# A change to a kernel

A Trainium2 kernel in raw Bass. Each change is traced through the code before it is run; then its result is given, and at the end why.

## The inputs

From the reference program:

~~~python
D_MODEL = 1024
BATCH = 1
SEQ = 512
DEPTH = 2
DEC_BATCH = 8
DEC_SEQ = 8
PAST_LEN = 2048
PAGE_SIZE = 128
N_HEADS = D_MODEL // 64
QK_NOPE = 64
QK_ROPE = 32
V_HEAD = 64
KV_LORA = D_MODEL // 4
Q_LORA = 3 * D_MODEL // 4
LATENT = KV_LORA + QK_ROPE
ROPE_THETA = 10000.0
ATTN_SCALE = (QK_NOPE + QK_ROPE) ** -0.5
Q_BLOCK = 128
D_POOL = D_MODEL
POOL_WINDOWS = (2, 4, 8, 16)
N_POOL_GROUPS = 4
POOL_GW = D_POOL // N_POOL_GROUPS
POOL_CTX = 15
D_FF = ((8 * D_MODEL // 3 + 127) // 128) * 128
CONV_W = 3
N_IN = Q_LORA + KV_LORA + QK_ROPE + D_POOL + 2 * D_MODEL
EPS = 1e-6
kernel_name = 'hybrid_pool_mla_convffn_decoder_step'
_drawn_inputs = setup_inputs
def setup_inputs(seed: int = 0) -> dict:
    key = jax.random.key(seed)
    ks = iter(list(jax.random.split(key, 32)))
    def nrm(shape, scale=1.0):
        return jax.random.normal(next(ks), shape, jnp.float32) * scale
    def gain(shape):
        return 1.0 + nrm(shape, 0.01)
    n_pages = PAST_LEN // PAGE_SIZE
    n_used = DEC_BATCH * n_pages
    n_phys = n_used + n_used // 4
    return {
        'x_prompt': nrm((BATCH, SEQ, D_MODEL)),
        'x_sample': nrm((DEC_BATCH, DEC_SEQ, D_MODEL)),
        'cache_latent': nrm((DEPTH, n_phys, PAGE_SIZE, LATENT)),
        'state_pool': nrm((DEPTH, DEC_BATCH, POOL_CTX, D_POOL)),
        'state_conv': nrm((DEPTH, DEC_BATCH, CONV_W - 1, 2 * D_FF)),
        'page_table': jax.random.permutation(next(ks), n_phys)[:n_used].reshape(DEC_BATCH, n_pages).astype(jnp.int32),
        'c_prompt': nrm((BATCH, D_MODEL)),
        'c_sample': nrm((DEC_BATCH, D_MODEL)),
        'w_ada': nrm((DEPTH, D_MODEL, 6 * D_MODEL), 0.5 * D_MODEL ** -0.5),
        'b_ada': nrm((DEPTH, 6 * D_MODEL), 0.01),
        'g_attn': gain((DEPTH, D_MODEL)),
        'w_in': nrm((DEPTH, D_MODEL, N_IN), D_MODEL ** -0.5),
        'g_q': gain((DEPTH, Q_LORA)),
        'w_uq': nrm((DEPTH, Q_LORA, N_HEADS * (QK_NOPE + QK_ROPE)), Q_LORA ** -0.5),
        'g_kv': gain((DEPTH, KV_LORA)),
        'w_uk': nrm((DEPTH, KV_LORA, N_HEADS, QK_NOPE), KV_LORA ** -0.5),
        'w_uv': nrm((DEPTH, KV_LORA, N_HEADS, V_HEAD), KV_LORA ** -0.5),
        'w_pool': nrm((DEPTH, N_POOL_GROUPS, POOL_GW, POOL_GW), POOL_GW ** -0.5),
        'pool_scale': gain((DEPTH, D_POOL)),
        'w_out': nrm((DEPTH, D_MODEL, D_MODEL), D_MODEL ** -0.5),
        'g_ffn': gain((DEPTH, D_MODEL)),
        'w_up': nrm((DEPTH, D_MODEL, 2 * D_FF), D_MODEL ** -0.5),
        'w_conv': nrm((DEPTH, CONV_W, 2 * D_FF), CONV_W ** -0.5),
        'b_conv': nrm((DEPTH, 2 * D_FF), 0.01),
        'w_down': nrm((DEPTH, D_FF, D_MODEL), D_FF ** -0.5),
        'g_final': gain((D_MODEL,)),
    }
def setup_inputs(seed=0):
    import zlib
    import numpy as np
    out = dict(_drawn_inputs(seed))
    spreads = {}
    factors = {'cache_latent': 4.098,
     'b_ada': 3.213,
     'g_attn': 5.98,
     'g_q': 27.622,
     'g_kv': 27.04,
     'pool_scale': 24.2,
     'g_ffn': 19.848,
     'b_conv': 22.733,
     'g_final': 30.28}
    for name, (base, spread) in spreads.items():
        noise = np.random.default_rng([zlib.crc32(name.encode()), seed]).standard_normal(out[name].shape)
        drawn = base * np.exp(spread * noise) if base else spread * noise
        out[name] = jnp.asarray(drawn.astype(out[name].dtype))
    for name, factor in factors.items():
        out[name] = (out[name] * factor).astype(out[name].dtype)
    return out
~~~

## The kernel

This version passes the check below. Parts that the changes do not touch are left out, as marked.

~~~python
import numpy as np
import concourse.bass as bass
from concourse import mybir
F32 = mybir.dt.float32
F32R = mybir.dt.float32r
I32 = mybir.dt.int32
ALU = mybir.AluOpType
ACT = mybir.ActivationFunctionType
AX = mybir.AxisListType
D = 1024
DEPTH = 2
TP, NB, NS = 512, 8, 8
TS = NB * NS
T = TP + TS
# ... lines 15 to 17 left out
NH, DN, DR, DV = 16, 64, 32, 64
KVL, QL = 256, 768
LAT = KVL + DR
SCALE = float((DN + DR) ** -0.5)
# ... lines 22 to 25 left out
KD, KQ, KF = D // 128, QL // 128, DF // 128
KC = KVL // 128
# ... lines 28 to 31 left out
NC = 1 + NB
# ... lines 33 to 36 left out
P_GA, P_GF, P_PS, P_BA, P_GQ, P_GK, P_ALL = 0, 8, 16, 24, 72, 78, 80
class Signal:
    def __init__(self, sem, per_layer, ahead=0):
        self.sem, self.per_layer, self.ahead = sem, per_layer, ahead
    def at(self, l, k):
        return l * self.per_layer + (k + self.ahead)
def build(nc, A, O):
# ... lines 44 to 51 left out
    raw_at = place[0]
# ... lines 53 to 58 left out
    causal = keep("causal", [128, 128])
# ... lines 60 to 70 left out
    softm = keep("softm", [128, 48])
    tab = keep("tab", [1, NB * NPG], I32)
    work = place[0]
# ... lines 74 to 76 left out
    arena = place[0]
    def at(name, shape, off, dt=F32):
        return nc.alloc_sbuf_tensor_at(name, shape, dt, offset=off)
    B = T * 4
# ... lines 81 to 98 left out
    krope = at("krope", [DR, T], a)
    a += B
    q_at = a
    qn = at("qn", [128, KD, T], a)
    qr = at("qr", [128, 4, T], a + KD * B)
    a += 12 * B
    end_at = a
# ... lines 106 to 110 left out
    ada_first = at("ada_first", [128, 2 * KD, D], arena + 2 * KD * B)
    ada_ring = [at(f"ada_ring{i}", [128, D], o) for i, o in enumerate((y0_at, y0_at + 4096, q_at + 18432, q_at + 22528))]
    ada_next = at("ada_next", [128, 3, D], arena + 22528)
    ada_rows = at("ada_rows", [128, 256], q_at + 26624)
    next_rows = at("next_rows", [128, 256], arena + 22528 + 3 * 4096)
# ... lines 116 to 118 left out
    win = at("win", [128, 2, UE], work)
    win2 = [None] + [at(f"win2_{g}", [128, 2, UE], o) for g, o in enumerate((cq_at, cq_at + 4 * B, cq_at + 8 * B), 1)]
    kv_sum = at("kv_sum", [128, 2, T], end_at + 2 * B)
# ... lines 122 to 126 left out
    gate_b = at("gate_b", [128, KD, T], cq_at)
    kn = at("kn", [128, KD, TP], arena)
    wukT = at("wukT", [128, KD, KVL], arena + 16384)
    qlat = at("qlat", [128, KC, NB, NH, NS], arena + 24576)
    qrs = at("qrs", [128, NB, NH, NS], arena + 32768)
    vn = at("vn", [128, 4, NH * DV], cq_at + KD * B)
# ... lines 133 to 141 stand in the diff
    sc = at("sc", [128, PAST + TS], end_at)
    pT = at("pT", [128, NPG + 1, 128], work)
    wuv = at("wuv", [128, KC, NH * DV], q_at)
    olatT = at("olatT", [128, KC, NH, NB, NS], q_at + 8192)
    olat = at("olat", [128, KVL], q_at + 16384)
    newk = at("newk", [TS, KVL], q_at + 16384 + 1024)
    newsc = at("newsc", [128, TS], end_at + (PAST + TS) * 4)
    a = arena + 2 * KD * B
# ... lines 150 to 153 left out
    conv = [[at("conv00", [128, ZE], a), at("conv01", [128, ZE], a + ZB)], [at("conv10", [128, ZE], work + 2 * ZB), None]]
# ... lines 155 to 159 left out
    zext = at("zext", [128, 2, ZE], work)
    conv_rows = at("conv_rows", [2 * NC, 2 * DF], arena)
    rows_in = at("rows_in", [128, 5, D], arena)
    c_rows = at("c_rows", [NC, D], arena + 20480)
    gf_rows = at("gf_rows", [KD, 128], arena + 28672)
    yT = at("yT", [128, KD, T], arena)
    y_rows = at("y_rows", [128, 2, D], arena + KD * B)
    PS = nc.alloc_psum_tensor("PS", [128, 8, 512], F32)
    def signal(name, per_layer=0, ahead=0):
        return Signal(nc.alloc_semaphore(name), per_layer, ahead)
# ... lines 170 to 177 left out
    N_TILE = dict(qkv=10, u=8, uq=12, pool=8, g=16, uk=8, uv=4, out=8, up=44, down=8)
    full = {k: signal(f"full_{k}", N_TILE[k]) for k in ("pool", "uk", "uv")}
# ... lines 180 to 196 left out
    cqn, ckvn = signal("cqn", 1), signal("ckvn", 1)
    lat_T, lat_ev, lat_out = signal("lat_T", 5), signal("lat_ev", 5), signal("lat_out", 32)
# ... lines 199 to 207 stand in the diff
    newk_T, newk_ev = signal("newk_T", 1), signal("newk_ev", 1)
    s_p, s_new, new_ev = signal("s_p", 4 * NB), signal("s_new", NB), signal("new_ev", NB)
# ... lines 210 to 214 left out
    act_hi_done, act_ready = signal("act_hi_done", KF), signal("act_ready", KF, 1)
    cl_T, cl_ev = signal("cl_T", 11), signal("cl_ev", 11, 1)
    cl_out = signal("cl_out", 32)
    x_new, x_down = signal("x_new", 1, 1), signal("x_down", KD)
    passed = [nc.alloc_semaphore(f"passed_{e}") for e in ("sp", "act", "dve", "pe", "pool")]
# ... lines 220 to 227 left out
    with nc.Block() as block:
        @block.sync
        def _(sp):
# ... lines 231 to 249 left out
            for l in range(DEPTH):
# ... lines 251 to 269 left out
                sp.wait_ge(x_new.sem, x_new.at(l, 0))
# ... lines 271 to 308 left out
                with sp.Fori(0, 2) as i:
                    for s in range(2):
                        dst = raw[:, s, 0:768].rearrange("p (k h n) -> p k h n", k=KQ, h=4)
                        sp.wait_ge(lo_ready.sem, lo_ready.at(l, U_QR + 2 * i + s - 1))
                        for j in range(4):
                            sp.dma_start(dst[:, :, j, :], w_uq[:, bass.ds(l, 1), :, bass.ds(8 * i + 4 * s + j, 1), DN:DN + DR]
# ... lines 315 to 333 left out
                sp.wait_ge(unit_used.sem, unit_used.at(l, U_OUT))
                keys_of(0)
# ... lines 336 to 342 stand in the diff
                for b in range(3, NB):
                    sp.wait_ge(spv.sem, spv.at(l, b - 2))
# ... lines 345 to 349 left out
                with sp.Fori(1, 4) as i:
# ... lines 351 to 353 left out
                with sp.Fori(0, KF) as j:
# ... lines 355 to 370 left out
        def _(act):
            def hi(l, u, i, slot):
                pieces = loads_before(u + 4) - loads_before(u + 2) if not isinstance(i, int) else 0
                act.wait_ge(loaded[slot].sem, 16 * (l * LOADS + loads_before(u + 2) + pieces * i))
                act.wait_ge(unit_used.sem, unit_used.at(l, u + 2 * i - 1))
                nc.scalar.activation(whi[:, slot], raw[:, slot], ACT.Copy).then_inc(hi_ready.sem, 1)
# ... lines 377 to 384 stand in the diff
                nc.scalar.activation(x[:, f, 0:TP], PS[:, b, 0:TP], ACT.Copy)
                nc.scalar.activation(x[:, f, TP:T], PS[:, b + 1, 0:TS], ACT.Copy).then_inc(start_ev.sem, 1)
# ... lines 387 to 393 left out
            def norm_squares(l):
                with act.Fori(0, KD // 2) as i:
# ... lines 396 to 398 left out
            def root_of(l, k, n):
                act.wait_ge(ssum_p.sem, ssum_p.at(l, k + 1))
                nc.scalar.activation(two(kv_sum[:, 1, :] if k == 2 else rinv[:]), PS[:, (0 if k == 0 else 6):(2 if k == 0 else 8), 0:HT], ACT.Sqrt, bias=eps[:, 0:1], scale=1.0 / n).then_inc(root.sem, 1)
            def norm_affine(l, k, gain, shift):
                with act.Fori(0, KD // 4) as i:
                    for s in range(4):
                        act.wait_ge(scaled.sem, scaled.at(l, KD * k + 4 * i + s + 1))
                        nc.scalar.activation(xn[:, s, 0:TP], xn[:, s, 0:TP], ACT.Identity,
                                             bias=mod[:, bass.ds(shift + 4 * i + s, 1), 0:1].rearrange("p a b -> p (a b)"),
                                             scale=gain[:, bass.ds(4 * i + s, 1), 0:1].rearrange("p a b -> p (a b)"))
# ... lines 409 to 422 left out
            for l in range(DEPTH):
# ... lines 424 to 466 left out
                nc.scalar.activation(two(krope[:]), PS[0:DR, 0:2, 0:HT], ACT.Copy).then_inc(free["qkv"].sem, 2)
# ... lines 468 to 499 left out
                def to_qn(f, s):
                    nc.scalar.activation(tile_of(qn, f), bank_pair(s), ACT.Copy).then_inc(free["uq"].sem, 1)
                def to_qr(f, s):
                    nc.scalar.activation(tile_of(qr, f), bank_pair(s), ACT.Copy).then_inc(free["uq"].sem, 1)
# ... lines 504 to 513 left out
                def to_gate_b(f, s):
                    nc.scalar.activation(tile_of(gate_b, f), bank_pair(s), ACT.Sigmoid).then_inc(free["g"].sem, 1)
                tiles(l, U_GB, 8, to_gate_b)
                for p in range(8):
                    act.wait_ge(full["uk"].sem, full["uk"].at(l, p + 1))
                    nc.scalar.activation(kn[:, p, :], PS[:, 2 * (p % 2), :], ACT.Copy)
                    nc.scalar.activation(wukT[:, p, :], PS[:, 2 * (p % 2) + 1, 0:KVL], ACT.Copy).then_inc(free["uk"].sem, 1)
                    if p % 4 == 3:
                        hi(l, U_UK + p // 4 + 2, 0, p // 4)
# ... lines 523 to 558 stand in the diff
                def latent_output(b):
                    act.wait_ge(so_T.sem, so_T.at(l, b + 1))
                    for c in range(KC):
                        last = nc.scalar.activation(olatT[:, c, :, b, :], PS[:, 7, 256 + 128 * c:384 + 128 * c].rearrange("p (h s) -> p h s", h=NH), ACT.Copy)
                    last.then_inc(so_a.sem, 1)
                def exponentials(b):
# ... lines 565 to 568 left out
                    nc.scalar.activation(sc[:, 0:PAST], PS[:, 0:4, :].rearrange("p a b -> p (a b)"), ACT.Exp,
                                         bias=softm[:, o + 6:o + 7], scale=SCALE, accum_out=softm[:, o + 7:o + 8])
                    nc.scalar.activation(sc[:, PAST:], newsc[:], ACT.Exp,
                                         bias=softm[:, o + 6:o + 7], scale=SCALE, accum_out=softm[:, o + 8:o + 9])
# ... lines 573 to 645 left out
                for n in range(11):
                    act.wait_ge(cl_T.sem, cl_T.at(l, n + 1))
                    nc.scalar.activation(conv_rows[:, 512 * n:512 * n + 512], PS[0:2 * NC, 4 + n % 4, :], ACT.Copy).then_inc(cl_ev.sem, 1)
                act.wait_ge(cl_ev.sem, cl_ev.at(l, 11))
# ... lines 650 to 663 left out
                act.sem_inc(passed[1], 1)
# ... lines 665 to 679 left out
        def _(pool):
            pool.sem_inc(lo_ready.sem, 2)
            pool.sem_inc(h_tile.sem, 4)
            def lo(l, u, slot):
                pool.wait_ge(hi_ready.sem, hi_ready.at(l, u + 1))
                nc.gpsimd.tensor_tensor(wlo[:, slot], raw[:, slot], whi[:, slot].bitcast(F32), ALU.subtract).then_inc(lo_ready.sem, 1)
            def norm_rests(l, k):
# ... lines 687 to 697 stand in the diff
                norm_rests(l, 0)
                with pool.Fori(1, U_OUT // 2) as i:
                    lo(l, 2 * i, 0)
                    lo(l, 2 * i + 1, 1)
# ... lines 702 to 720 stand in the diff
                    lo(l, U_OUT + 2 + 2 * i, 0)
                    lo(l, U_OUT + 3 + 2 * i, 1)
                norm_rests(l, 1)
                with pool.Fori(0, (UNITS - U_UP - 2) // 2) as i:
# ... lines 725 to 727 left out
        def _(dve):
            v = nc.vector
            def flat(ap):
                return ap.rearrange("p a b -> p (a b)")
            def by_seq(ap):
                return ap.rearrange("p (b c) -> p b c", b=NB)
            def over_tokens(ap):
                return ap.unsqueeze(2).broadcast_to([128, NB, NS])
            v.memset(eps[:], EPS).then_inc(eps_set.sem, 1)
# ... lines 737 to 743 stand in the diff
                    v.drain()
                dve.wait_ge(sq.sem, sq.at(l, f + (KD * k + 1)))
                if isinstance(f, int) and f == 0:
# ... lines 747 to 749 left out
            def sum_squares(l):
                add_squares(l, 0, 0, 0)
                add_squares(l, 0, 1, 1)
                with dve.Fori(1, KD // 2) as i:
# ... lines 754 to 760 left out
            def normalise(l, k, gain, shift):
                with dve.Fori(0, KD // 4) as i:
                    for s in range(4):
                        f = 4 * i + s
                        dve.wait_ge(h_tile.sem, h_tile.at(l, KD * k + f - 3))
                        v.tensor_tensor(xn[:, s, :], flat(x[:, bass.ds(f, 1), :]), rinv[:], ALU.mult)
# ... lines 767 to 770 left out
                        v.tensor_tensor(t, t, over_tokens(flat(mod[:, bass.ds(f + shift, 1), 1:NC])), ALU.add).then_inc(scaled.sem, 1)
            def residual(l, phase, gate, u0, units, m, s):
# ... lines 773 to 779 left out
                v.tensor_tensor(t, by_seq(PS[:, 2 * s + 1, TP - HT:HT]), over_tokens(g[:, 1:NC]), ALU.mult).then_inc(free[phase].sem, 1)
                v.drain()
                v.tensor_tensor(xm[:, TP:T], xm[:, TP:T], gated_s, ALU.add)
            for l in range(DEPTH):
                if l == 0:
                    sum_squares(0)
                def modulation(l, r, biased=True):
                    dve.wait_ge(ada_T.sem, ada_T.at(l, r + 1))
                    vector = mod[:, KD * r:KD * r + KD, :].rearrange("p (j c) n -> p j c n", c=2)
                    bias = par[:, P_BA + KD * r:P_BA + KD * r + KD].rearrange("p (j c) -> p j c", c=2)
                    for c in range(2):
                        turned = PS[:, 6, 128 * c:128 * c + 128].rearrange("p (j n) -> p j n", j=4)
                        if biased:
                            last = v.tensor_tensor(vector[:, :, c, :], turned[:, :, 0:NC], bias[:, :, c].unsqueeze(2).broadcast_to([128, 4, NC]), ALU.add)
                        else:
                            last = v.tensor_copy(vector[:, :, c, :], turned[:, :, 0:NC])
                    last.then_inc(mod_ev.sem, 1)
# ... lines 797 to 828 left out
                dve.sem_inc(passed[2], 1)
# ... lines 830 to 892 left out
                dve.sem_inc(passed[2], 1)
                for g in range(4):
                    if g < 3:
                        window_mean(g + 1)
                    for m in (2 * g, 2 * g + 1):
                        dve.wait_ge(full["pool"].sem, full["pool"].at(l, m + 1))
                        b = 4 + 2 * (m % 2)
                        v.tensor_scalar(two(uext[:, m, 0:T]), PS[:, b:b + 2, 0:HT], par[:, P_PS + m:P_PS + m + 1], None, ALU.mult).then_inc(free["pool"].sem, 1)
                    v.drain()
                    for m in (2 * g, 2 * g + 1):
                        dve.wait_ge(free["g"].sem, free["g"].at(l, m + 1))
                        v.tensor_tensor(uext[:, m, 0:T], uext[:, m, 0:T], gate_a[:, m % 2, :], ALU.mult).then_inc(gated.sem, 1)
                v.drain()
                for t in range(4):
                    v.stream_shuffle(tmp[:, 0, :], qr[:, t, :], mask=half_turn)
                    v.tensor_tensor(qr[:, t, :], qr[:, t, :], rope[:, 0, :], ALU.mult)
                    v.drain()
                    v.tensor_tensor(tmp[:, 0, :], tmp[:, 0, :], rope[:, 1, :], ALU.mult)
                    v.drain()
                    v.tensor_tensor(qr[:, t, :], qr[:, t, :], tmp[:, 0, :], ALU.add)
                    v.drain()
                v.drain().then_inc(q_roped.sem, 1)
                v.drain()
                dve.wait_ge(free["uv"].sem, free["uv"].at(l, 4))
# ... lines 917 to 939 stand in the diff
                        v.reciprocal(softm[:, 12 + a:13 + z], softm[:, 8 + a:9 + z])
# ... lines 941 to 960 stand in the diff
                    v.tensor_copy(ropeT[b % 2][:], PS[:, 6, :]).then_inc(kt_d.sem, 1)
# ... lines 962 to 964 left out
                def maximum(b, g):
                    o = 16 + 16 * (b % 2)
                    dve.wait_ge(s_p.sem, s_p.at(l, 4 * b + g + 1))
                    v.tensor_reduce(softm[:, o + g:o + g + 1], PS[:, g, :], AX.X, ALU.max)
                def new_scores(b):
# ... lines 970 to 973 left out
                    v.tensor_reduce(softm[:, o + 4:o + 5], newsc[:], AX.X, ALU.max)
                def scores(b):
# ... lines 976 to 989 left out
                    v.tensor_scalar(softm[:, o + 6:o + 7], softm[:, o + 5:o + 6], -SCALE, None, ALU.mult).then_inc(s_max.sem, 1)
                def outputs(b):
# ... lines 992 to 1003 left out
                    v.tensor_scalar(olat[:], PS[:, 7, 0:KVL], softm[:, o + 10:o + 11], None, ALU.mult).then_inc(so_d.sem, 1)
# ... lines 1005 to 1036 left out
                def convolve(j, s, buf):
# ... lines 1038 to 1045 left out
                    v.scalar_tensor_tensor(c, zext[:, s, 0:ZE - 2], convp[:, 0, bass.ds(f, 1)], c, ALU.mult, ALU.add).then_inc(zconv.sem, 1)
                def gate_value(j, buf):
                    v.drain()
                    dve.wait_ge(silud.sem, silud.at(l, j + 1))
                    v.tensor_tensor(conv[buf][0][:, 0:ZE - 2], conv[buf][0][:, 0:ZE - 2], conv[buf][1][:, 0:ZE - 2], ALU.mult).then_inc(prod.sem, 1)
                def act_rest(j, buf):
# ... lines 1052 to 1055 left out
                    v.tensor_tensor(by_seq(al[:, TP:T]), by_seq(conv[buf][0][:, ZS:ZE])[:, :, 0:NS], by_seq(ah[:, TP:T]), ALU.subtract).then_inc(act_ready.sem, 1)
# ... lines 1057 to 1077 left out
                v.drain().then_inc(x_new.sem, 1)
# ... lines 1079 to 1087 left out
        def _(pe):
            mm = nc.tensor.matmul
            pe.sem_inc(unit_used.sem, 2)
            def turn(out, src, k):
                return nc.tensor.transpose(out, src, ident[0:k, 0:k])
            pe.wait_ge(x_in.sem, 32)
            pe.wait_ge(const_in.sem, 16 * 8)
            for f in range(KD):
# ... lines 1096 to 1099 left out
                turn(PS[:, 2 * (f % 2) + 1, 0:TS], rows_in[0:TS, 4, 128 * f:128 * f + 128], TS).then_inc(start_T.sem, 1)
            for f in range(KD):
                turn(PS[:, 4, NC * f:NC * f + NC], c_rows[:, 128 * f:128 * f + 128], NC)
            turn(PS[:, 4, 128:128 + KD], gf_rows[:], KD).then_inc(start_T.sem, 1)
# ... lines 1104 to 1136 left out
            def banks_free_of(l, phase):
                pe.wait_ge(free[phase].sem, free[phase].at(l, N_TILE[phase]))
                pe.sem_inc(passed[3], 1)
# ... lines 1140 to 1144 left out
            for l in range(DEPTH):
# ... lines 1146 to 1177 left out
                turn(PS[:, 0, 384:448], rows[0:64, 8, :], 64).then_inc(par_T.sem, 1)
# ... lines 1179 to 1181 left out
                pe.sem_inc(passed[3], 1)
                for c in range(7):
                    turn(PS[:, 4 + c // 4, 128 * (c % 4):128 * (c % 4) + 128], rows[:, 9 + c, :], 128)
                turn(PS[:, 5, 384:448], rows[0:64, 16, :], 64).then_inc(prev_T.sem, 1)
# ... lines 1186 to 1199 left out
                for s in range(2):
                    use(l, U_KR + s)
                    products(s, 4, h_hi, h_lo, 4 * s, 0, first=s == 0, last=s == 1, m=DR).then_inc(unit_used.sem, 1)
                    ada_pair(6 + s)
                banks_free_of(l, "qkv")
                for f in range(KD):
# ... lines 1206 to 1210 left out
                    if f == 5:
                        pe.wait_ge(root.sem, root.at(l, 3))
                        pe.sem_inc(passed[3], 1)
# ... lines 1214 to 1224 left out
                for n in range(5):
                    m = 128 if n < 4 else TS
                    if n >= 2:
                        pe.wait_ge(lat_ev.sem, lat_ev.at(l, n - 1))
                        pe.sem_inc(passed[3], 1)
                    for c in range(KC):
                        turn(PS[0:m, 4 + n % 2, 128 * c:128 * c + 128], ckv[:, c, 128 * n:128 * n + m], 128)
                    turn(PS[0:m, 4 + n % 2, KVL:LAT], krope[:, 128 * n:128 * n + m], DR).then_inc(lat_T.sem, 1)
# ... lines 1233 to 1270 left out
                for p in range(8):
# ... lines 1272 to 1277 left out
                    for k in range(2):
                        for part in (whi, wlo):
                            o = 512 * k + 128 * (p % 4)
                            r = mm(PS[:, b + 1, 128 * k:128 * k + 128], part[:, s, o:o + 128], ident_r[:], start=part is whi, stop=part is wlo)
# ... lines 1282 to 1284 left out
                banks_free_of(l, "uk")
                for n in range(4):
# ... lines 1287 to 1289 left out
                    pe.wait_ge(free["uv"].sem, free["uv"].at(l, n - 1))
                    for kb in (2 * (n % 2), 2 * (n % 2) + 1):
                        for k in range(2):
                            for o, parts in ((ckv_hi, (whi, wlo)), (ckv_lo, (whi,))):
                                for part in parts:
                                    r = mm(PS[:, kb, :], o[:, k, 128 * kb:128 * kb + 128], part[:, s, 512 * k:512 * k + 512],
                                           start=(k == 0 and o is ckv_hi and part is whi), stop=(k == 1 and o is ckv_lo))
                    r.then_inc(full["uv"].sem, 1)
# ... lines 1298 to 1300 left out
                for h in range(NH):
                    p, s = h // 2, 64 * (h % 2)
                    for c in range(KC):
# ... lines 1304 to 1352 stand in the diff
                    if b >= 1:
                        pe.wait_ge(new_ev.sem, new_ev.at(l, b))
                    for g in range(4):
                        pe.wait_ge(pages_in[b % 3][g].sem, pages_in[b % 3][g].at(l, 16 * 4 * (b // 3 + 1)))
                    for t in range(4):
                        for g in range(4):
                            r = mm(PS[32 * g:32 * g + 32, 6, 128 * t:128 * t + 128], pages[b % 3][:, 4 * g + t, KVL:LAT], ident[:], start=True, stop=True)
                    r.then_inc(kt_p.sem, 1)
                def turn_keys(b, g):
# ... lines 1362 to 1367 left out
                    for c in range(KC):
                        for j in range(4):
                            r = turn(PS[:, 4 + c, 128 * j:128 * j + 128], pages[b % 3][:, 4 * g + j, 128 * c:128 * c + 128], 128)
# ... lines 1371 to 1373 left out
                def rope_scores(b):
# ... lines 1375 to 1377 left out
                    for g in range(4):
                        mm(PS[:, g, :], query(qrs[32 * g:32 * g + 32], b), ropeT[b % 2][32 * g:32 * g + 32, :], start=True, stop=False)
                def scores(b, g):
                    pe.wait_ge(kt_a.sem, kt_a.at(l, 4 * b + g + 1))
                    pe.wait_ge(kt_d.sem, kt_d.at(l, 5 * b + g + 2))
                    for c in range(KC):
                        r = mm(PS[:, g, :], query(qlat[:, c], b), keysT[g % 2][:, c, :], start=False, stop=c == KC - 1)
                    r.then_inc(s_p.sem, 1)
                def new_scores(b):
                    for c in range(KC):
                        mm(PS[:, 6, 0:TS], query(qlat[:, c], b), ckv[:, c, TP:T], start=c == 0, stop=False)
                    mm(PS[:, 6, 0:TS], query(qrs[0:DR], b), krope[:, TP:T], start=False, stop=True).then_inc(s_new.sem, 1)
                def turn_output(b):
                    pe.wait_ge(so_d.sem, so_d.at(l, b + 1))
                    for c in range(KC):
                        r = turn(PS[:, 7, 256 + 128 * c:384 + 128 * c], olat[:, 128 * c:128 * c + 128], 128)
                    r.then_inc(so_T.sem, 1)
                def all_scores(b):
                    turn_rope(b)
                    turn_keys(b, 0)
                    rope_scores(b)
# ... lines 1399 to 1405 stand in the diff
                    if b >= 2:
                        turn_output(b - 2)
# ... lines 1408 to 1413 left out
                def turn_scores(b, g):
                    if g < 4:
                        for j in range(4):
                            o = 512 * g + 128 * j
                            r = turn(PS[:, (4, 5, 6, 4)[g], 128 * j:128 * j + 128], sc[:, o:o + 128], 128)
                    else:
                        r = turn(PS[0:TS, 5, 0:128], sc[:, PAST:], 128)
                    r.then_inc(spt_p.sem, 1)
                def values(b, g):
                    for j in range(4 * g, 4 * g + 4):
                        mm(PS[:, 7, 0:KVL], pT[:, j, :], pages[b % 3][:, j, 0:KVL], start=j == 0, stop=False)
                def all_values(b):
# ... lines 1426 to 1451 left out
                    mm(PS[:, 7, 0:KVL], pT[0:TS, NPG, :], newk[:], start=False, stop=True).then_inc(spv.sem, 1)
                pe.wait_ge(qrs_ready.sem, qrs_ready.at(l, 1))
# ... lines 1454 to 1474 left out
                for n in range(11):
                    if n >= 4:
                        pe.wait_ge(cl_ev.sem, cl_ev.at(l, n - 3))
# ... lines 1478 to 1480 left out
                pe.wait_ge(act_ready.sem, act_ready.at(l, KF))
                banks_free_of(l, "up")
                pe.wait_ge(cl_ev.sem, cl_ev.at(l, 11))
                pe.sem_inc(passed[3], 1)
                for m in range(KD):
                    pe.wait_ge(free["down"].sem, free["down"].at(l, m - 1))
                    for c in range(3):
                        w = 3 * m + c
                        use(l, U_DOWN + w)
                        products(w % 2, min(8, KF - 8 * c), act_hi, act_lo, 8 * c, m % 2, first=c == 0, last=c == 2).then_inc(unit_used.sem, 1)
# ... lines 1491 to 1497 left out
            for n in range(5):
# ... lines 1499 to 1501 left out
                for f in range(KD):
                    o = 128 * (f % 4)
                    r = turn(PS[0:m, 2 * (n % 2) + f // 4, o:o + 128], yT[:, f, 128 * n:128 * n + m], 128)
# ... lines 1505 to 1511 left out
def constants():
    tok = np.arange(128)
    half = DR // 2
    freq = np.float32(10000.0) ** (-np.arange(half, dtype=np.float32) / np.float32(half))
    pos = np.concatenate([np.arange(TP), np.tile(PAST + np.arange(NS), NB)]).astype(np.float32)
    ang = (pos[None, :] * freq[:, None]).astype(np.float32)
    cos, sin = np.cos(ang), np.sin(ang)
    rope = np.stack([np.tile(np.concatenate([cos, cos]), (4, 1)), np.tile(np.concatenate([-sin, sin]), (4, 1))], 1)
    ramp = np.ones((4, 16), np.float32)
    for g, w in enumerate(WINDOWS):
        ramp[g, :15] = w / np.minimum(np.arange(15) + 1.0, w)
# ... lines 1523 to 1529 stand in the diff
        "rope": np.ascontiguousarray(rope.reshape(128, 2 * T)).astype(np.float32),
    }
def kernel(**inputs):
# ... lines 1533 to 1536 left out
    for name in _ORDER:
        arrays[name] = np.ascontiguousarray(inputs[name])
# ... lines 1539 to 1547 left out
~~~

## The check

Each version is built for the chip and then run in the instruction-level simulator with its race detector on. The run must end, and the outputs must be finite and agree with the reference within bounds. A version can fail by a data race, a semaphore race, a deadlock, NaN or inf, wrong values, a read of memory that it has not written, or a refusal by the build. The simulator fills memory that was never written with NaN and refuses most reads of bytes that still belong to an earlier tile.

## Change 1, to the kernel above

~~~diff
--- before.py
+++ after.py
@@ -133,9 +133,8 @@
     q96 = at("q96", [96, 2, TP], ckv_at)
     k96 = at("k96", [96, 2, TP], ckv_at + 4096)
     NP = 1280
-    prob = at("prob", [128, NP], work)
-    v64 = at("v64", [128, 2, 4, DV], work + NP * 4)
-    probT = at("probT", [128, NP], end_at)
+    prob = [at("prob0", [128, NP], work), at("prob1", [128, NP], raw_at + 18432)]
+    probT = [at("probT0", [128, NP], end_at), at("probT1", [128, NP], arena + 18432)]
     pages = [at(f"pages{i}", [128, NPG, LAT], o) for i, o in enumerate((raw_at, arena, cq_at + KD * B))]
     keysT = [at("keysT0", [128, 2, 512], arena + 18432), at("keysT1", [128, 2, 512], ckv_at)]
     ropeT = [at("ropeT0", [128, 512], arena + 22528), at("ropeT1", [128, 512], ckv_at + 4096)]
@@ -199,9 +198,9 @@
     last_ready, last_T, last_ev, last_out = signal("last_ready", 1), signal("last_T", 1), signal("last_ev", 1), signal("last_out", 32)
     y_ready, q_roped, gated = signal("y_ready", 4), signal("q_roped", 1), signal("gated", KD, 2)
     qlat_p, qlat_ev, qrs_ready = signal("qlat_p", 1), signal("qlat_ev", 1), signal("qrs_ready", 1)
-    q_asm, k_asm, v_asm = signal("q_asm", NH), signal("k_asm", NH), signal("v_asm", NH)
+    q_asm, k_asm = signal("q_asm", NH), signal("k_asm", NH)
     qk, smax, expd, normed = signal("qk", 4 * NH), signal("smax", 4 * NH), signal("expd", 4 * NH), signal("normed", NH)
-    pt_p, pt_ev, pv, o_done = signal("pt_p", NH), signal("pt_ev", NH, 1), signal("pv", NH), signal("o_done", NH, 1)
+    pt_p, pt_ev, pv, o_done = signal("pt_p", NH), signal("pt_ev", NH), signal("pv", NH // 2), signal("o_done", NH // 2)
     pages_in = [[signal(f"pages_in{s}{g}", (3 if s < 2 else 2) * 16 * 4) for g in range(4)] for s in range(3)]
     wuv_in = signal("wuv_in", 16)
     kt_p, kt_d, kt_a = signal("kt_p", 5 * NB), signal("kt_d", 5 * NB), signal("kt_a", 4 * NB)
@@ -336,7 +335,7 @@
                 sp.wait_ge(qlat_p.sem, qlat_p.at(l, 1))
                 sp.wait_ge(k_asm.sem, k_asm.at(l, NH))
                 keys_of(1)
-                sp.wait_ge(v_asm.sem, v_asm.at(l, NH))
+                sp.wait_ge(pv.sem, pv.at(l, NH // 2))
                 keys_of(2)
                 sp.wait_ge(q_asm.sem, q_asm.at(l, NH))
                 sp.dma_start(wuv[:], A["w_uv"][bass.ds(l, 1)].rearrange("a (k p) h n -> p (a k) (h n)", p=128)).then_inc(wuv_in.sem, 16)
@@ -377,8 +376,7 @@
             for phase in ("qkv", "u", "uq", "g", "uk", "uv", "up"):
                 act.sem_inc(free[phase].sem, 2)
             act.sem_inc(ada_ev.sem, 2)
-            for readout in (pt_ev, cl_ev):
-                act.sem_inc(readout.sem, 1)
+            act.sem_inc(cl_ev.sem, 1)
             for f in range(KD):
                 act.wait_ge(start_T.sem, f + 1)
                 b = 2 * (f % 2)
@@ -523,36 +521,36 @@
                 for n in range(4):
                     act.wait_ge(full["uv"].sem, full["uv"].at(l, n + 1))
                     nc.scalar.activation(vn[:, 2 * (n % 2):2 * (n % 2) + 2, 512 * (n // 2):512 * (n // 2) + 512], PS[:, 2 * (n % 2):2 * (n % 2) + 2, :], ACT.Copy).then_inc(free["uv"].sem, 1)
+                def head_query(h):
+                    s = h % 2
+                    nc.scalar.activation(q96[0:DN, s, :], qn[64 * s:64 * s + 64, h // 2, 0:TP], ACT.Copy, scale=-SCALE).then_inc(q_asm.sem, 1)
+                def exponentials_of(h):
+                    for qb in range(4):
+                        act.wait_ge(smax.sem, smax.at(l, 4 * h + qb + 1))
+                        o = 64 * qb * (qb + 1)
+                        nc.scalar.activation(prob[h % 2][:, o:o + 128 * (qb + 1)], PS[:, qb, 0:128 * (qb + 1)], ACT.Exp,
+                                             bias=softm[:, 4 * (h % 2) + qb:4 * (h % 2) + qb + 1], scale=-1.0, accum_out=softm[:, 8 + qb:9 + qb]).then_inc(expd.sem, 1)
+                def turned_probs(h):
+                    t = probT[h % 2]
+                    act.wait_ge(pt_p.sem, pt_p.at(l, h + 1))
+                    nc.scalar.activation(t[:, 0:512], PS[:, 4, :], ACT.Copy)
+                    nc.scalar.activation(t[:, 512:896], PS[:, 5, 0:384], ACT.Copy)
+                    nc.scalar.activation(t[:, 896:1280], PS[:, 6, 0:384], ACT.Copy).then_inc(pt_ev.sem, 1)
+                head_query(0)
+                head_query(1)
                 act.wait_ge(qlat_p.sem, qlat_p.at(l, 1))
                 for c in range(KC):
                     for g in range(2):
-                        for h8 in range(8):
-                            last = nc.scalar.activation(qlat[:, c, :, 2 * h8 + g, :], PS[:, 4 + 2 * c + g, 64 * h8:64 * h8 + 64].rearrange("p (b s) -> p b s", b=NB), ACT.Copy)
+                        last = nc.scalar.activation(qlat[:, c].rearrange("p b (h g) s -> p g h b s", g=2)[:, g],
+                                                    PS[:, 4 + 2 * c + g, :].rearrange("p (h b s) -> p h b s", h=8, b=NB), ACT.Copy)
                 last.then_inc(qlat_ev.sem, 1)
-                def prompt_head(i, j):
-                    h = 4 * i + j
-                    for qb in range(4):
-                        act.wait_ge(smax.sem, smax.at(l, 4 * h + qb + 1))
-                        o = 64 * qb * (qb + 1)
-                        nc.scalar.activation(prob[:, o:o + 128 * (qb + 1)], PS[:, qb, 0:128 * (qb + 1)], ACT.Exp,
-                                             bias=softm[:, 4 + qb:5 + qb], scale=SCALE, accum_out=softm[:, 8 + qb:9 + qb]).then_inc(expd.sem, 1)
-                    act.wait_ge(pt_p.sem, pt_p.at(l, h + 1))
-                    nc.scalar.activation(probT[:, 0:512], PS[:, 4, :], ACT.Copy)
-                    nc.scalar.activation(probT[:, 512:896], PS[:, 5, 0:384], ACT.Copy)
-                    nc.scalar.activation(probT[:, 896:1280], PS[:, 6, 0:384], ACT.Copy).then_inc(pt_ev.sem, 1)
-                def head_query(p, s):
-                    nc.scalar.activation(q96[0:DN, s, :], qn[64 * s:64 * s + 64, bass.ds(p, 1), 0:TP].rearrange("p a b -> p (a b)"),
-                                         ACT.Copy).then_inc(q_asm.sem, 1)
-                head_query(0, 0)
-                head_query(0, 1)
-                with act.Fori(0, 3) as i:
-                    for j in range(4):
-                        prompt_head(i, j)
-                        head_query(2 * i + (j // 2 + 1), j % 2)
-                for j in range(4):
-                    prompt_head(3, j)
-                    if j < 2:
-                        head_query(7, j)
+                for h in range(NH):
+                    exponentials_of(h)
+                    if h > 0:
+                        turned_probs(h - 1)
+                    if h + 2 < NH:
+                        head_query(h + 2)
+                turned_probs(NH - 1)
                 def keys(b, g):
                     act.wait_ge(kt_p.sem, kt_p.at(l, 5 * b + g + 2))
                     nc.scalar.activation(keysT[g % 2][:, 0, :], PS[:, 4, :], ACT.Copy).then_inc(kt_a.sem, 1)
@@ -687,11 +685,11 @@
                 for f in range(KD):
                     pool.wait_ge(affine.sem, affine.at(l, KD * k + f + 1))
                     nc.gpsimd.tensor_tensor(h_lo[:, f, :], xn[:, f % 4, :], h_hi[:, f, :].bitcast(F32), ALU.subtract).then_inc(h_tile.sem, 1)
-            def head_parts(p, s, j):
-                pool.sem_inc(passed[4], 1)
-                nc.gpsimd.tensor_copy(q96[DN:96, s, :], qr[32 * j:32 * j + 32, bass.ds(p[0], 1), 0:TP].rearrange("p a b -> p (a b)"))
+            def head_parts(h):
+                s, j = h % 2, h % 4
+                nc.gpsimd.tensor_scalar(q96[DN:96, s, :], qr[32 * j:32 * j + 32, h // 4, 0:TP], -SCALE, None, ALU.mult)
                 nc.gpsimd.drain()
-                nc.gpsimd.tensor_copy(k96[0:DN, s, :], kn[64 * s:64 * s + 64, bass.ds(p[1], 1), :].rearrange("p a b -> p (a b)")).then_inc(k_asm.sem, 1)
+                nc.gpsimd.tensor_copy(k96[0:DN, s, :], kn[64 * s:64 * s + 64, h // 2, :]).then_inc(k_asm.sem, 1)
             for l in range(DEPTH):
                 lo(l, 0, 0)
                 lo(l, 1, 1)
@@ -702,19 +700,11 @@
                 nc.gpsimd.drain()
                 pool.wait_ge(free["uv"].sem, free["uv"].at(l, 4))
                 pool.wait_ge(q_roped.sem, q_roped.at(l, 1))
-                head_parts((0, 0), 0, 0)
-                nc.gpsimd.drain()
-                head_parts((0, 0), 1, 1)
-                with pool.Fori(0, 3) as i:
-                    for j in range(4):
-                        nc.gpsimd.drain()
-                        pool.wait_ge(qk.sem, qk.at(l, 16 * i + (4 * j + 4)))
-                        head_parts((i + (j + 2) // 4, 2 * i + (j // 2 + 1)), j % 2, (j + 2) % 4)
-                for j in range(2):
+                for h in range(NH):
+                    if h >= 2:
+                        pool.wait_ge(qk.sem, qk.at(l, 4 * (h - 1)))
+                    head_parts(h)
                     nc.gpsimd.drain()
-                    pool.wait_ge(qk.sem, qk.at(l, 4 * (12 + j) + 4))
-                    head_parts((3, 7), j, j + 2)
-                nc.gpsimd.drain()
                 lo(l, U_OUT, 0)
                 lo(l, U_OUT + 1, 1)
                 with pool.Fori(0, (U_UP - U_OUT) // 2) as i:
@@ -737,7 +727,7 @@
             v.memset(cond[:], 0.0).then_inc(cond_zero.sem, 1)
             for g in (sq_used, gated, zconv, free["pool"], free["out"], free["down"]):
                 dve.sem_inc(g.sem, 2)
-            for readout in (o_done, act_ready, x_new):
+            for readout in (act_ready, x_new):
                 dve.sem_inc(readout.sem, 1)
             def add_squares(l, k, f, s):
                 if not (isinstance(f, int) and f == 0):
@@ -917,23 +907,13 @@
                 for s in range(2):
                     v.tensor_copy(k96[DN:96, s, :], krope[:, 0:TP])
                 for j in range(4):
-                    for t in range(4):
-                        v.tensor_copy(qrs[0:DR, :, 4 * t + j, :], by_seq(qr[32 * j:32 * j + 32, t, TP:T]))
-                def out_head(p, s, n):
-                    dve.wait_ge(pv.sem, pv.at(l, n))
-                    gb = flat(gate_b[64 * s:64 * s + 64, bass.ds(p, 1), 0:TP])
-                    v.tensor_tensor(gb, gb, PS[64 * s:64 * s + 64, 7, :], ALU.mult).then_inc(o_done.sem, 1)
-                def prompt_head(i, j):
-                    h = 4 * i + j
-                    s = j % 2
-                    if not isinstance(i, int) or h >= 2:
-                        dve.wait_ge(pv.sem, pv.at(l, h - 1))
-                    v.tensor_copy(v64[:, s], vn[:, :, bass.ds(DV * h, DV)]).then_inc(v_asm.sem, 1)
+                    v.tensor_copy(qrs[0:DR].rearrange("p b (t j) s -> p j t b s", j=4)[:, j], qr[32 * j:32 * j + 32, :, TP:T].rearrange("p t (b s) -> p t b s", b=NB))
+                v.drain()
+                def maxima(h):
                     for qb in range(4):
                         dve.wait_ge(qk.sem, qk.at(l, 4 * h + (qb + 1)))
-                        v.tensor_reduce(softm[:, qb:qb + 1], PS[:, qb, 0:128 * (qb + 1)], AX.X, ALU.max)
-                        v.drain()
-                        v.tensor_scalar(softm[:, 4 + qb:5 + qb], softm[:, qb:qb + 1], -SCALE, None, ALU.mult).then_inc(smax.sem, 1)
+                        v.tensor_reduce(softm[:, 4 * (h % 2) + qb:4 * (h % 2) + qb + 1], PS[:, qb, 0:128 * (qb + 1)], AX.X, ALU.min).then_inc(smax.sem, 1)
+                def normalised(h):
                     for blocks in ((0, 1, 2), (3,)):
                         a, z = blocks[0], blocks[-1]
                         dve.wait_ge(expd.sem, expd.at(l, 4 * h + (z + 1)))
@@ -941,20 +921,23 @@
                         v.drain()
                         for qb in blocks:
                             o = 64 * qb * (qb + 1)
-                            pr = prob[:, o:o + 128 * (qb + 1)]
+                            pr = prob[h % 2][:, o:o + 128 * (qb + 1)]
                             v.tensor_scalar(pr, pr, softm[:, 12 + qb:13 + qb], None, ALU.mult)
                     v.drain().then_inc(normed.sem, 1)
-                    if not isinstance(i, int) or h >= 1:
-                        out_head(2 * i + (j - 1) // 2, (j - 1) % 2, h)
-                for j in range(4):
-                    prompt_head(0, j)
-                for j in range(1, 4):
-                    last = v.tensor_copy(qrs[32 * j:32 * j + 32], qrs[0:DR])
-                last.then_inc(qrs_ready.sem, 1)
-                with dve.Fori(1, 4) as i:
-                    for j in range(4):
-                        prompt_head(i, j)
-                out_head(7, 1, 16)
+                def out_pair(p):
+                    dve.wait_ge(pv.sem, pv.at(l, p + 1))
+                    gb = gate_b[:, p, 0:TP]
+                    v.tensor_tensor(gb, gb, PS[:, 7, :], ALU.mult).then_inc(o_done.sem, 1)
+                for h in range(NH):
+                    maxima(h)
+                    if h >= 3 and h % 2 == 1:
+                        out_pair(h // 2 - 1)
+                    normalised(h)
+                    if h == 3:
+                        for j in range(1, 4):
+                            last = v.tensor_copy(qrs[32 * j:32 * j + 32], qrs[0:DR])
+                        last.then_inc(qrs_ready.sem, 1)
+                out_pair(NH // 2 - 1)
                 v.drain()
                 def rope_keys(b):
                     dve.wait_ge(kt_p.sem, kt_p.at(l, 5 * b + 1))
@@ -1304,49 +1287,47 @@
                         r = mm(PS[:, 4 + 2 * c + h % 2, 64 * p:64 * p + 64], wukT[s:s + 64, p, 128 * c:128 * c + 128],
                                qn[s:s + 64, p, TP:T], start=True, stop=True)
                 r.then_inc(qlat_p.sem, 1)
-                def head_scores(h, s, blocks, first=False):
-                    if blocks[0] == 0:
-                        pe.wait_ge(q_asm.sem, q_asm.at(l, h + 1))
-                        pe.wait_ge(k_asm.sem, k_asm.at(l, h + 1))
-                    for qb in blocks:
-                        if not first:
-                            pe.wait_ge(expd.sem, expd.at(l, 4 * h + (qb - 3)))
+                def head_scores(h):
+                    s = h % 2
+                    pe.wait_ge(q_asm.sem, q_asm.at(l, h + 1))
+                    pe.wait_ge(k_asm.sem, k_asm.at(l, h + 1))
+                    for qb in range(4):
+                        if h > 0:
+                            pe.wait_ge(expd.sem, expd.at(l, 4 * (h - 1) + qb + 1))
                         mm(PS[:, qb, 0:128 * (qb + 1)], q96[:, s, 128 * qb:128 * qb + 128], k96[:, s, 0:128 * (qb + 1)],
                            start=True, stop=False)
                         mm(PS[:, qb, 128 * qb:128 * qb + 128], ident[:], causal[:], start=False, stop=True).then_inc(qk.sem, 1)
                 def turn_probs(h):
                     pe.wait_ge(normed.sem, normed.at(l, h + 1))
-                    pe.wait_ge(pt_ev.sem, pt_ev.at(l, h))
+                    if h == 0:
+                        pe.wait_ge(qlat_ev.sem, qlat_ev.at(l, 1))
+                    else:
+                        pe.wait_ge(pt_ev.sem, pt_ev.at(l, h))
                     for kb in range(4):
                         for qb in range(kb, 4):
                             o = 64 * qb * (qb + 1) + 128 * kb
                             c = 128 * (qb - kb) + (256 if kb == 3 else 0)
-                            r = turn(PS[:, 4 + min(kb, 2), c:c + 128], prob[:, o:o + 128], 128)
+                            r = turn(PS[:, 4 + min(kb, 2), c:c + 128], prob[h % 2][:, o:o + 128], 128)
                     r.then_inc(pt_p.sem, 1)
-                def head_values(h, s):
-                    pe.wait_ge(pt_ev.sem, pt_ev.at(l, h + 1))
-                    pe.wait_ge(v_asm.sem, v_asm.at(l, h + 1))
-                    pe.wait_ge(o_done.sem, o_done.at(l, h))
+                def pair_values(p):
+                    pe.wait_ge(pt_ev.sem, pt_ev.at(l, 2 * p + 2))
+                    if p > 0:
+                        pe.wait_ge(o_done.sem, o_done.at(l, p))
                     for kb, o in enumerate((0, 512, 896, 1152)):
-                        r = mm(PS[64 * s:64 * s + 64, 7, 128 * kb:TP], v64[:, s, kb, :], probT[:, o:o + TP - 128 * kb],
-                               start=kb == 0, stop=kb == 3)
+                        for s in range(2):
+                            h = 2 * p + s
+                            r = mm(PS[64 * s:64 * s + 64, 7, 128 * kb:TP], vn[:, kb, DV * h:DV * h + DV], probT[s][:, o:o + TP - 128 * kb],
+                                   start=kb == 0, stop=kb == 3)
                     r.then_inc(pv.sem, 1)
-                def head(h, s, last=False):
-                    if not last:
-                        head_scores(h + 1, 1 - s, (0, 1))
+                banks_free_of(l, "uv")
+                head_scores(0)
+                for h in range(NH):
+                    if h + 1 < NH:
+                        head_scores(h + 1)
+                    if h >= 2 and h % 2 == 0:
+                        pair_values(h // 2 - 1)
                     turn_probs(h)
-                    if not last:
-                        head_scores(h + 1, 1 - s, (2, 3))
-                    head_values(h, s)
-                pe.wait_ge(v_asm.sem, v_asm.at(l, 1))
-                banks_free_of(l, "uv")
-                pe.wait_ge(qlat_ev.sem, qlat_ev.at(l, 1))
-                head_scores(0, 0, (0, 1, 2, 3), first=True)
-                with pe.Fori(0, NH // 2 - 1) as i:
-                    head(2 * i, 0)
-                    head(2 * i + 1, 1)
-                head(NH - 2, 0)
-                head(NH - 1, 1, last=True)
+                pair_values(NH // 2 - 1)
                 def turn_rope(b):
                     if b >= 2:
                         pe.wait_ge(spt_a.sem, spt_a.at(l, 2 * (b - 1)))
@@ -1399,7 +1380,7 @@
                     turn_keys(b, 1)
                     scores(b, 0)
                     if b == 0:
-                        pe.wait_ge(o_done.sem, o_done.at(l, NH))
+                        pe.wait_ge(o_done.sem, o_done.at(l, NH // 2))
                         for c in range(KC):
                             r = turn(PS[0:TS, 7, 128 * c:128 * c + 128], ckv[:, c, TP:T], 128)
                         r.then_inc(newk_T.sem, 1)
@@ -1523,7 +1504,7 @@
     return {
         "ident": np.eye(128, dtype=np.float32),
         "ones": np.ones((128, 128), np.float32),
-        "causal": np.where(tok[None, :] <= tok[:, None], 0, -1e30).astype(np.float32),
+        "causal": np.where(tok[None, :] <= tok[:, None], 0, 1e30).astype(np.float32),
         "causal_s": np.where((np.arange(2 * TS - NS)[None, :] >= TS - NS) & (np.arange(2 * TS - NS)[None, :] - (TS - NS) <= (tok % NS)[:, None]),
                              0, -1e30).astype(np.float32),
         "ramp": np.tile(ramp.reshape(1, 64), (128, 1)).astype(np.float32),
~~~

### Trace

1. Hunks in the diff's order.
   - Buffers: `prob` and `probT` become two buffers each (`prob1` at `raw_at + 18432`, `probT1` at `arena + 18432`); `v64` goes.
   - Signals: `v_asm` goes; `pt_ev` and `o_done` lose their `ahead`; `pv` and `o_done` count 8 per layer.
   - SP: `keys_of(2)` waits on `pv`.
   - ACT: initial `pt_ev` increment dropped; queries scaled by `-SCALE`; `qlat` copies merged; head loop unrolled.
   - Pool: `head_parts` unrolled, with a scaled rope part; `passed[4]` increments dropped.
   - DVE: initial `o_done` increment dropped; `qrs` copies merged; `maxima` (a min), `normalised`, `out_pair`.
   - PE: `head_scores`, `turn_probs`, `pair_values`; a new `o_done` threshold; `causal` becomes +1e30.

2. Space. `pages0` is 16·288·4 = 18432 bytes, so `prob1` (5120 bytes) starts exactly where it ends. `probT1` covers arena 18432 to 23552, inside `wukT` (16384 to 24576) and past `pages1` (0 to 18432). `wukT` is last read by the latent-query matmuls. ACT waits `qlat_p` before its first `turned_probs`, which closes the reuse. `keysT0` and `ropeT0` take those bytes afterwards: their writers wait on `kt_p`, raised by PE work behind `pair_values(7)`. The Trainium skill's TensorE page has matmuls start and complete in program order, so that holds.

3. Signs. The scores hold −SCALE·q·k, and masked entries add +1e30. `ALU.min` gives m = −max. `ACT.Exp` with `scale=-1.0` and bias m gives exp(s − max), and masked entries go to 0. Both query parts carry `-SCALE`: `qn` through ACT and `qr` through the Pool `tensor_scalar`, an SBUF-only operand pair with an immediate. Values agree.

4. Merged copies. The `qlat` source has free dims h, b, s; the destination `"p b (h g) s -> p g h b s"` at g addresses head 2h+g, matching the bank `4 + 2 * c + h % 2`. `qrs` at j addresses head 4t+j from `qr[32j.., t]`. Each has three free dims, so indices and shapes are sound.

5. Do the `softm` columns clash? Maxima use 0–3 or 4–7 by parity, sums 8–11, reciprocals 12–15. ACT writes sums for h+1 only after `smax` for h+1, which DVE issues after `normalised(h)` and its drain. Columns 0–3 are rewritten for h+2 after `normalised(h)` waited on all of `expd(h)`. Closed.

6. Do the double buffers recycle safely?
   - `prob[h%2]`: before `exponentials_of(h)`, ACT ran `turned_probs(h-2)`, which waited on `pt_p` for h−2.
   - `probT[0]` at h = 2: ACT needs `pt_p` 3. PE issues head_scores(3), pair_values(0), turn_probs(2), so pair 0 completes first.
   - Last trip: pair_values(7) waits `pt_ev` 16.
   - Banks 4–6: turn_probs(0) waits `qlat_ev`; later trips wait `pt_ev.at(l, h)`, the copy of h−1 with no `ahead`. Closed.

7. Bank 7. `pair_values(p)` opens two groups on partitions 0–63 and 64–127. The skill's PSUM page makes the zero region bank × quadrant, so neither start clears the other. p = 1 waits `o_done` 1, raised by DVE at h = 3. `pv` 1 is raised by PE at h = 2, after head_scores(3). DVE at h = 3 runs maxima(3) and then waits `pv` 1, so there is no cycle. At the end, `out_pair(7)` waits `pv` 8 and PE's `newk` turn waits `o_done` 8. Counts agree.

8. Query and key slots. `head_query(h+2)` follows `exponentials_of(h)`, which implies the scores of h were complete. Pool at h ≥ 2 waits `qk.at(l, 4 * (h - 1))`, all four blocks of head h−2. Closed for rows 0–63 of both operands and rows 64–95 of `q96`.

9. Waits removed with `v_asm`. Who writes rows 64–95 of `k96`? DVE does, through `v.tensor_copy(k96[DN:96, s, :], krope[:, 0:TP])` for s = 0, 1, once per layer. Before the change PE ran `pe.wait_ge(v_asm.sem, v_asm.at(l, 1))` ahead of `head_scores(0, ...)`. That increment came from DVE in `prompt_head`, after the `k96` copies, so it ordered them before the first matmul. It is gone.

10. Does another wait replace it? The new prelude on PE is `banks_free_of(l, "uv")`, raised by ACT. Then `head_scores(0)` waits `q_asm` (ACT's `head_query`) and `k_asm` (Pool's `head_parts`), and `if h > 0` skips `expd`. Does Pool carry DVE's progress? Its waits are `free["uv"]` and `q_roped`. DVE raises `q_roped` with `v.drain().then_inc(q_roped.sem, 1)`, then drains, waits on `free["uv"]`, and only then copies into `k96`. So `q_roped` precedes the copies. ACT's path to `q_asm` 1 goes through `full["uv"]`, raised by PE. No chain reaches the copies.

11. First trip, l = 0. PE's `mm(PS[:, 0, 0:128], q96[:, 0, 0:128], k96[:, 0, 0:128], ...)` reads 96 rows of `k96`, including 64–95 of slot 0. DVE's write of the same bytes is ordered with neither ACT's nor Pool's increments. DVE may well be earlier in time, since Pool does two operations first, but nothing guarantees it. Later DVE signals (`smax`, `normed`, `qrs_ready`) come after the scores are computed and cannot order this read. Head 1 is safe: it waits `expd` 1, which needs `smax` 1, behind both copies. Only slot 0 is exposed, in each layer. The lines left out just before the latent-query matmuls are not shown, but every printed DVE signal raised between the copies and `head_scores(0)` has been removed.

12. Remaining places. `qrs_ready` at h = 3 follows a drain and is waited on before sample scores. `pages2` over `vn` waits `pv` 8, the last `vn` read. The dropped `passed[4]` increments meet no printed wait.

13. Ranking: waits balance, values agree and reuse is ordered. The one fault is the lost DVE→PE ordering on `k96[64:96, 0]`, unordered on every schedule. A race detector should report it when the first prompt head's scores read those rows; stale bytes there would be a consequence only on an unlucky schedule. The forecast is a data race.

Verdict before the run: it fails with a data race (chance of passing: 6 in 100).

### Result

The version failed with a data race.

~~~text
RaceCondition: Single-core race (core 0)
READ(k96_121) without proper synchronization with prior op WRITE(k96_121) which is DVE instruction #187, but this READ is only synchronized with DVE instructions through #186.
Prior Instruction I-8593 : DVE TensorCopy wait:S[free_uv]>=6 out=[dt.float32@k96_121_set+65536:[[1024, 32], [1, 512]]] in=[dt.float32@krope_82_set:[[576, 32], [1, 512]]] 
Current Instruction I-13817 :  PE Matmult wait:S[k_asm]>=1 out=[dt.float32@PS_set:[[4096, 128], [1, 128]]] in=[dt.float32@k96_121_set:[[1024, 96], [1, 128]], dt.float32@q96_120_set:[[1024, 96], [1, 128]]] start_tensor_calc=True stop_tensor_calc=False tile_size=(128, 128) tile_position=(0, 0) 
~~~

## Trying a fix

Steps 9 to 11 found this. The message's `WRITE(k96_121)`, DVE #187 behind `free_uv` >= 6, is the `krope` copy; the `READ` is the PE matmul behind `k_asm` >= 1. A dedicated signal raised on the last copy restores the DVE to PE order that `v_asm` carried.

~~~diff
--- before.py
+++ after.py
@@ -199,5 +199,5 @@
     y_ready, q_roped, gated = signal("y_ready", 4), signal("q_roped", 1), signal("gated", KD, 2)
     qlat_p, qlat_ev, qrs_ready = signal("qlat_p", 1), signal("qlat_ev", 1), signal("qrs_ready", 1)
-    q_asm, k_asm = signal("q_asm", NH), signal("k_asm", NH)
+    q_asm, k_asm, k_roped = signal("q_asm", NH), signal("k_asm", NH), signal("k_roped", 1)
     qk, smax, expd, normed = signal("qk", 4 * NH), signal("smax", 4 * NH), signal("expd", 4 * NH), signal("normed", NH)
     pt_p, pt_ev, pv, o_done = signal("pt_p", NH), signal("pt_ev", NH), signal("pv", NH // 2), signal("o_done", NH // 2)
@@ -906,5 +906,6 @@
                 dve.wait_ge(free["uv"].sem, free["uv"].at(l, 4))
                 for s in range(2):
-                    v.tensor_copy(k96[DN:96, s, :], krope[:, 0:TP])
+                    last = v.tensor_copy(k96[DN:96, s, :], krope[:, 0:TP])
+                last.then_inc(k_roped.sem, 1)
                 for j in range(4):
                     v.tensor_copy(qrs[0:DR].rearrange("p b (t j) s -> p j t b s", j=4)[:, j], qr[32 * j:32 * j + 32, :, TP:T].rearrange("p t (b s) -> p t b s", b=NB))
@@ -1320,4 +1321,5 @@
                                    start=kb == 0, stop=kb == 3)
                     r.then_inc(pv.sem, 1)
+                pe.wait_ge(k_roped.sem, k_roped.at(l, 1))
                 banks_free_of(l, "uv")
                 head_scores(0)
~~~

The increment follows both slots' copies, and PE waits for it before any prompt score. It rises once per layer and the threshold is l + 1. DVE reaches it without needing a later PE score, so no cycle forms. It takes one semaphore where `v_asm` freed one. The remaining risk is a second fault hidden behind the first, in the new double buffers or bank 7; the printed waits appear to cover both. Chance of passing: 87 in 100.

The patched version passed the check.

The run confirms that the wait for `k_roped` closes the race and that no second fault showed; the patched version was not run on a chip. The patch cures the fault. PE now waits for both slots' copies before head 0, as it did before the change, although head 0 reads slot 0 alone. The rest of the change stays, and the printed lines show no other place to mend.

## Why change 1 failed

The deciding rule comes from the code and a skill page. Engines run independently, and a semaphore is what orders a DVE write before a PE read. The PSUM page of the Trainium skill says that an increment attached to an engine instruction fires on completion.

Before the change, `pe.wait_ge(v_asm.sem, v_asm.at(l, 1))` protected these rows.

A chip would be exposed too. If PE got there first it would multiply leftover bytes in rows 64–95. That is not run.

The trace in hindsight. The forecast was right. Steps 9 to 11 decided it: they listed what went with `v_asm`, showed that no other chain reached the copies, and named slot 0.

The message settles the point that step 11 left open: the unseen lines before the latent-query matmuls hold no wait that orders this pair. The patched version keeps the shown `prob`, `probT` and bank 7 schedule and adds only `k_roped`, and the check reported no fault in it.

To carry over. When a change removes a buffer together with its semaphore, list every earlier read and write that the removed wait also ordered, and find another ordering for each one that conflicts with a later access by the waiting engine.
